# A change to a kernel

A Trainium2 kernel in raw Bass. Each change is traced through the code before it is run; then its result is given, and at the end why.

## The inputs

From the reference program:

~~~python
D_MODEL = 1024
BATCH = 1
SEQ = 256
DEPTH = 1
DEC_BATCH = 8
DEC_SEQ = 8
PAST_LEN = 2048
PAGE_SIZE = 128
D_CONV = D_MODEL // 2
CONV_WIDTH = 3
D_POOL = D_MODEL // 2
POOL_WINDOWS = (2, 4, 8, 16)
N_POOL_GROUPS = len(POOL_WINDOWS)
POOL_GROUP = D_POOL // N_POOL_GROUPS
POOL_HIST = max(POOL_WINDOWS) - 1
D_IN_PROJ = 3 * D_CONV + D_POOL + 2 * D_MODEL
SPLITS = [D_CONV, 2 * D_CONV, 3 * D_CONV, 3 * D_CONV + D_POOL, 3 * D_CONV + D_POOL + D_MODEL]
N_EXPERTS = 32
TOP_K = 4
D_EXPERT = D_MODEL
SWIGLU_LIMIT = 7.0
SWIGLU_ALPHA = 1.702
MOE_BLOCK = 128
LN_EPS = 1e-5
DEEPNORM_ALPHA = (2 * DEPTH) ** 0.25
DEEPNORM_BETA = (8 * DEPTH) ** -0.25
kernel_name = "hybrid_conv_pool_moe_decode_step"
_drawn_inputs = setup_inputs
def setup_inputs(seed: int = 0) -> dict:
    key = jax.random.key(seed)
    ks = jax.random.split(key, 26)
    def nrm(k, shape, scale):
        return jax.random.normal(k, shape, jnp.float32) * scale
    L, D, E, F = DEPTH, D_MODEL, N_EXPERTS, D_EXPERT
    return {
        "x_prompt": nrm(ks[0], (BATCH, SEQ, D), 1.0),
        "x_sample": nrm(ks[1], (DEC_BATCH, DEC_SEQ, D), 1.0),
        "c_prompt": nrm(ks[2], (BATCH, D), 1.0),
        "c_sample": nrm(ks[3], (DEC_BATCH, D), 1.0),
        "state_conv": nrm(ks[4], (L, DEC_BATCH, CONV_WIDTH - 1, D_CONV), 1.0),
        "state_pool": nrm(ks[5], (L, DEC_BATCH, POOL_HIST, D_POOL), 1.0),
        "w_ada": nrm(ks[6], (L, D, 6 * D), 0.5 * D ** -0.5),
        "b_ada": nrm(ks[7], (L, 6 * D), 0.02),
        "w_in": nrm(ks[8], (L, D, D_IN_PROJ), D ** -0.5),
        "conv_w": nrm(ks[9], (L, CONV_WIDTH, D_CONV), CONV_WIDTH ** -0.5),
        "w_out_a": nrm(ks[10], (L, D_CONV, D), D_CONV ** -0.5),
        "w_pool": nrm(ks[11], (L, N_POOL_GROUPS, POOL_GROUP, POOL_GROUP), POOL_GROUP ** -0.5),
        "ls_pool": 1.0 + nrm(ks[12], (L, D_POOL), 0.02),
        "w_out_b": nrm(ks[13], (L, D_POOL, D), D_POOL ** -0.5),
        "w_o": nrm(ks[14], (L, D, D), DEEPNORM_BETA * D ** -0.5),
        "ln1_g": 1.0 + nrm(ks[15], (L, D), 0.02),
        "ln1_b": nrm(ks[16], (L, D), 0.02),
        "w_router": nrm(ks[17], (L, D, E), D ** -0.5),
        "b_router": nrm(ks[18], (L, E), 0.01),
        "w_up": nrm(ks[19], (L, E, D, 2 * F), D ** -0.5),
        "b_up": nrm(ks[20], (L, E, 2 * F), 0.02),
        "w_down": nrm(ks[21], (L, E, F, D), DEEPNORM_BETA * F ** -0.5),
        "b_down": nrm(ks[22], (L, E, D), 0.02),
        "ln2_g": 1.0 + nrm(ks[23], (L, D), 0.02),
        "ln2_b": nrm(ks[24], (L, D), 0.02),
    }
def setup_inputs(seed=0):
    import zlib
    import numpy as np
    out = dict(_drawn_inputs(seed))
    spreads = {}
    factors = {'ls_pool': 33.834,
     'b_router': 26.016,
     'b_up': 26.596,
     'b_down': 42.538,
     'ln2_g': 24.454,
     'ln2_b': 23.958,
     'ln1_g': 2.679,
     'state_conv': 4.571,
     'ln1_b': 5.989}
    for name, (base, spread) in spreads.items():
        noise = np.random.default_rng([zlib.crc32(name.encode()), seed]).standard_normal(out[name].shape)
        drawn = base * np.exp(spread * noise) if base else spread * noise
        out[name] = __import__('jax').numpy.asarray(drawn.astype(out[name].dtype))
    for name, factor in factors.items():
        out[name] = (out[name] * factor).astype(out[name].dtype)
    return out
~~~

## The kernel

This version passes the check below. Parts that the changes do not touch are left out, as marked.

~~~python
from contextlib import ExitStack
import numpy as np
import concourse.bass as bass
from concourse import mybir
F32R = mybir.dt.float32r
F32 = mybir.dt.float32
BF16 = mybir.dt.bfloat16
I32 = mybir.dt.int32
U32 = mybir.dt.uint32
ALU = mybir.AluOpType
ACT = mybir.ActivationFunctionType
AX_X = mybir.AxisListType.X
P = 128
D = 1024
DC = 512
KC = D // P
NP_TOK = 256
NSEQ, TSEQ = 8, 8
NS_TOK = NSEQ * TSEQ
NT = NP_TOK + NS_TOK
ROWS = (P, P, NS_TOK)
NC_ROWS = 1 + NSEQ
HIST_C, HIST_P = 2, 15
WINDOWS = (2, 4, 8, 16)
E = 32
TOPK = 4
SLOTS = 64
# ... lines 28 to 33 left out
C_SEL = C_INV + 4 * HIST_P
# ... lines 35 to 38 left out
RING = 6
CH = 4096
UP_CHUNKS, DOWN_CHUNKS = 4, 4
EXPERT_CHUNKS = UP_CHUNKS + DOWN_CHUNKS
FRONT_CHUNKS = 24
ADA_N = ((0, 1, 2, 3), (7, 9, 11, 13), (15, 17, 19, 21))
# ... lines 45 to 54 stand in the diff
PROJ = [f"proj{4 * m4 + j}" for m4 in IN_ORDER for j in range(4)]
PROJ[28:28] = [f"pool{g}" for g in range(4)] + list(STATES)
LATE = (
    [f"out_a{m}" for m in range(8)] + [f"out_b{m}" for m in range(8)]
# ... lines 59 to 61 left out
FRONT = (
    [(name, n % 8) for n, name in enumerate(EARLY)]
    + [("ada1", 7), ("ada2", 7)]
    + [(name, (n + 6) % 7) for n, name in enumerate(PROJ)]
    + [(name, n % 8) for n, name in enumerate(LATE)]
)
FRONT.insert(FRONT.index(("o11", 4)) + 1, ("o12", 7))
# ... lines 69 to 78 left out
def front_place(name):
    bank = dict(FRONT)[name]
    return bank, in_bank(bank).index(name)
def front_uses(bank):
    return len(in_bank(bank))
def program(nc, a, o):
    ctx = ExitStack()
    with ctx:
        def sb(name, shape, dt=F32):
            return ctx.enter_context(nc.sbuf_tensor(name, shape, dt))
        def sem(name):
            return ctx.enter_context(nc.semaphore(name))
        start = -(-nc.sbuf_base // 32) * 32
        ring = sb("ring", [P, RING, CH])
        front = sb("front", [P, 18720])
        hx = sb("hx", [P, 3, D])
        parts_home = sb("parts_home", [P, 4 * D])
# ... lines 96 to 99 left out
        mod_rows = nc.dram_tensor("mod_rows", [NC_ROWS, 6 * D], F32)
        bank = [ctx.enter_context(nc.psum_tensor(f"bank{b}", [P, 512], F32)) for b in range(8)]
        def region(t, at, *shape):
            n = int(np.prod(shape))
            v = t[:, at:at + n]
            if len(shape) == 2:
                return v.rearrange("p (a b) -> p a b", a=shape[0])
            if len(shape) == 3:
                return v.rearrange("p (a b c) -> p a b c", a=shape[0], b=shape[1])
            return v
# ... lines 110 to 119 left out
        inv_count = region(const, C_INV, 4, HIST_P)
        slot_of_row = const[:, C_SLOT:C_BF]
        u_T = region(front, 0, KC, NT)
        ring_parts = nc.alloc_sbuf_tensor_at("ring_parts", [P, RING, CH], F32R, offset=start)
        u_low = nc.alloc_sbuf_tensor_at("u_low", [P, KC, NT], F32R, offset=start + 4 * RING * CH)
        u_high = nc.alloc_sbuf_tensor_at("u_high", [P, KC, NT], F32R, offset=start + 4 * (RING * CH + 18720))
        b_T = region(front, 2560, 4, NT)
        c_T = region(front, 3840, 4, NT)
        z_p = region(front, 5120, 4, HIST_C + NP_TOK)
        z_s = region(front, 6152, 4, NSEQ, HIST_C + TSEQ)
        pool_p = region(front, 6472, 4, HIST_P + NP_TOK)
        pool_s = region(front, 7556, 4, NSEQ, HIST_P + TSEQ)
        diff_T = region(front, 8292, 4, NT)
        y_in_T = region(front, 9572, 4, NT)
        yg_T = region(front, 10852, 4, NT)
        ga_T = region(front, 12132, KC, NT)
        gb_T = region(front, 14692, KC, NT)
        sum_p = region(front, 17252, 2, HIST_P + NP_TOK)
        sum_s = region(front, 17800, 2, NSEQ, HIST_P + TSEQ)
        keep_s = region(front, 18168, 4, NSEQ, HIST_C)
        keep_ps = region(front, 18232, 4, NSEQ, HIST_P)
        c_rows = region(front, 12132, D)
        chan_rows = region(front, 13156, P)
        conv_hist = region(front, 10852, DC)
# ... lines 144 to 147 left out
        out_rows = region(parts_home, 0, 3, D)
        tail_rows = region(front, 0, 4 * D)
        norm2_pairs = region(front, 4 * D, 2, 512)
        share = region(front, 8292, 2, 512)
        sg_c = region(small, 0, KC, NC_ROWS)
        sc_T = region(small, 72, KC, NC_ROWS)
# ... lines 154 to 160 stand in the diff
        hot = region(front, 6144, NT)
        S_first = region(front, 7952, 3, SLOTS)
        S = region(front, 6472, 3 * SLOTS // 2).bitcast(BF16).rearrange("p (t s) -> p t s", t=3)
# ... lines 164 to 176 left out
        Y = region(front, 14180, 6, 512)
        route_rows = region(front, 17934, 2, 3, 4 * E)
        chosen = region(front, 17934, 3 * TOPK * E).rearrange("p (t k e) -> p t k e", t=3, k=TOPK)
        onehot_T = nc.alloc_sbuf_tensor_at("onehot_T", [P, 3 * P], F32R, offset=start + 4 * (RING * CH + 6664))
        O_parts = nc.alloc_sbuf_tensor_at("O_parts", [P, 2, 512], F32R, offset=start + 4 * (RING * CH + 11368))
# ... lines 182 to 185 left out
        stats = region(front, 17252, 12)
# ... lines 187 to 189 left out
        ln_rows = region(front, 10852, D)
        ab_rows = region(front, 8292, D)
# ... lines 192 to 207 left out
        bank_free = [sem(f"bank_free{b}") for b in range(8)]
        chunk_landed = [sem(f"chunk_landed{s}") for s in range(RING)]
        chunk_used = [sem(f"chunk_used{s}") for s in range(RING)]
# ... lines 211 to 223 left out
        bias_landed = sem("bias_landed")
# ... lines 225 to 230 left out
        conv_ready = sem("conv_ready")
# ... lines 232 to 236 left out
        var_ready = sem("var_ready")
        w_high_ready = sem("w_high_ready")
        w_low_ready = sem("w_low_ready")
# ... lines 240 to 245 stand in the diff
        sqrt_ready = sem("sqrt_ready")
        scale2_landed = [sem("scale2_prompt_landed"), sem("scale2_sample_landed")]
        sqrt_table = sem("sqrt_table")
# ... lines 249 to 254 left out
        exp_ready = sem("exp_ready")
        mask_ready = sem("mask_ready")
        rounds_ready = sem("rounds_ready")
# ... lines 258 to 264 stand in the diff
        rank_rows_ready = sem("rank_rows_ready")
        cleared = sem("cleared")
        sums_cleared = sem("sums_cleared")
# ... lines 268 to 285 left out
        def front_slot(n):
            return FRONT_SLOT[n]
        def in_slot(n):
            return [m for m in range(n + 1) if front_slot(m) == front_slot(n)]
        def landed_by(n):
            return 16 * len([m for m in in_slot(n) if m != IN_N[0]])
        def last_in_slot(s):
            return max(n for n in range(FRONT_CHUNKS) if front_slot(n) == s)
        def expert_chunk_at(c):
            if c < UP_CHUNKS:
                return ring[:, EXPERT_SLOT[c], :]
            s, half = divmod(c - UP_CHUNKS, 2)
            return ring[:, EXPERT_SLOT[UP_CHUNKS + s], half * 2048:(half + 1) * 2048]
        def last_result(n):
            if n in (3, 13, 21):
                return f"ada{(3, 13, 21).index(n)}"
            if n in IN_N:
                return f"proj{4 * IN_ORDER[IN_N.index(n)] + 3}"
            return {OUTA_N: "out_a7", OUTB_N: "out_b7", O_N[1]: "o12"}.get(n)
        def wait_chunk_read(eng, n):
            if last_result(n) is None:
                eng.wait_ge(chunk_used[front_slot(n)], len([m for m in in_slot(n) if last_result(m) is None]))
            else:
                wait_full(eng, last_result(n))
        LAST_PROJ = f"proj{4 * IN_ORDER[7] + 3}"
        def wait_full(eng, name):
            b, n = front_place(name)
            eng.wait_ge(bank_full[b], n + 1)
            return bank[b]
        def wait_read(eng, name):
            b, n = front_place(name)
            eng.wait_ge(bank_free[b], n + 1)
        @block.sync
        def _(sp):
            w_ada = a["w_ada"][0].rearrange("(k p) n -> p k n", p=P)
# ... lines 321 to 328 stand in the diff
                sp.dma_start(dst, src).then_inc(chunk_landed[s], 16)
            def ada_chunk(third, i):
                front_chunk(ADA_N[third][i], w_ada[:, 2 * i:2 * i + 2, third * 2048:(third + 1) * 2048], (2, 2048))
            def in_chunk(i):
                m = IN_ORDER[i]
                front_chunk(IN_N[i], w_in[:, :, m * 512:(m + 1) * 512], (8, 512))
            def x_rows_in():
                sp.dma_start(hx[:, 0:2, :], a["x_prompt"][0].rearrange("(t p) d -> p t d", p=P)).then_inc(x_landed, 16)
                sp.dma_start(hx[0:NS_TOK, 2, :], a["x_sample"].rearrange("s t d -> (s t) d")).then_inc(x_landed, 16)
            def store_mod(n):
                wait_read(sp, f"ada{n}")
                for q in range(4):
                    sp.dma_start(mod_rows[:, n * 2048 + q * 512:n * 2048 + (q + 1) * 512],
                                 mod[32 * q:32 * q + NC_ROWS, n, :]).then_inc(mod_stored, 16)
            sp.dma_start(const[:, 0:C_ONE], a["const"][:, 0:C_ONE]).then_inc(const_landed, 16)
            sp.dma_start(c_rows[0:1, :], a["c_prompt"]).then_inc(rows_landed, 16)
            sp.dma_start(c_rows[1:NC_ROWS, :], a["c_sample"]).then_inc(rows_landed, 16)
            sp.dma_start(chan_rows[0:12, :], a["conv_w"][0].rearrange("j (b i) -> (j b) i", i=P)).then_inc(rows_landed, 16)
            sp.dma_start(chan_rows[12:16, :], a["ls_pool"][0].rearrange("(b i) -> b i", i=P)).then_inc(rows_landed, 16)
            x_rows_in()
            ada_chunk(0, 0)
            sp.wait_ge(ones_ready, 1)
            sp.dma_start(b_ada_rows[0:4, :, :], a["b_ada"][0].rearrange("(n q m) -> q n m", n=3, q=4)).then_inc(bada_landed, 16)
            for i in (1, 2, 3):
                ada_chunk(0, i)
            sp.dma_start(conv_hist[0:NSEQ * HIST_C, :], a["state_conv"][0].rearrange("s t d -> (s t) d")).then_inc(hist_landed, 16)
            sp.dma_start(pool_hist[0:NSEQ * HIST_P, :], a["state_pool"][0].rearrange("s t d -> (s t) d")).then_inc(hist_landed, 16)
            w_first = w_in[:, :, IN_ORDER[0] * 512:(IN_ORDER[0] + 1) * 512]
            first = ring[:, front_slot(IN_N[0]), :].rearrange("p (a b) -> p a b", a=8)
            for i in range(4):
                sp.dma_start(first[:, 2 * i:2 * i + 2, :], w_first[:, 2 * i:2 * i + 2, :]).then_inc(first_in_landed[i], 16)
            sp.dma_start(const[:, C_ONE:], a["const"][:, C_ONE:]).then_inc(tables_landed, 16)
# ... lines 361 to 371 left out
            front_chunk(OUTA_N, a["w_out_a"][0].rearrange("(k p) n -> p k n", p=P), (4, D))
            ada_chunk(2, 2)
            front_chunk(OUTB_N, a["w_out_b"][0].rearrange("(k p) n -> p k n", p=P), (4, D))
            ada_chunk(2, 3)
            def o_chunk(i):
                front_chunk(O_N[i], a["w_o"][0, i * 512:(i + 1) * 512, :].rearrange("(k p) n -> p k n", p=P), (4, D))
            o_chunk(0)
            for r in ROW_SLOT:
                wait_chunk_read(sp, last_in_slot(r))
            store_mod(2)
            def mod_for_tokens(at, to, prompt_landed, sample_landed):
                lo, hi = at - 2 * D, to - 2 * D
                sp.dma_start(ring[:, ROW_SLOT[0], lo:hi], mod_rows[0, at:to].partition_broadcast(P)).then_inc(prompt_landed, 16)
                for s in range(NSEQ):
                    sp.dma_start(ring[TSEQ * s:TSEQ * (s + 1), ROW_SLOT[1], lo:hi],
                                 mod_rows[1 + s, at:to].partition_broadcast(TSEQ)).then_inc(sample_landed, 16)
            sp.dma_start(ring[:, ROW_SLOT[0], 3 * D:], a["ln1_g"][0].partition_broadcast(P)).then_inc(norm1_landed, 16)
            sp.dma_start(ring[:, ROW_SLOT[1], 3 * D:], a["ln1_b"][0].partition_broadcast(P)).then_inc(norm1_landed, 16)
            mod_for_tokens(2 * D, 4 * D, norm1_landed, norm1_landed)
            sp.wait_ge(mod_stored, 16 * 8)
            mod_for_tokens(4 * D, 5 * D, scale2_landed[0], scale2_landed[1])
            wait_full(sp, LAST_PROJ)
            x_rows_in()
            o_chunk(1)
            def expert_chunk(c, e):
# ... lines 397 to 399 left out
                    src = a["w_down"][0].rearrange("e (m p b) n -> p e m (b n)", m=DOWN_CHUNKS, p=P)[:, e, c - UP_CHUNKS]
                sp.dma_start(expert_chunk_at(c), src).then_inc(expert_landed[c], 16)
            for c in range(EXPERT_CHUNKS):
# ... lines 403 to 408 stand in the diff
            sp.wait_ge(table_ready, 1)
            ends_with = {UP_CHUNKS - 1: B_UP[1], EXPERT_CHUNKS - 1: B_DOWN}
            def store_outputs():
                outs = (o["y_p"][0, 0:P], o["y_p"][0, P:2 * P])
                for t in range(2):
                    sp.wait_ge(y_ready, t + 1)
                    sp.dma_start(outs[t], out_rows[:, t, :]).then_inc(y_stored, 16)
                sp.wait_ge(y_ready, 3)
                y_s = o["y_s"].rearrange("s t d -> (s t) d")
                for h in range(2):
                    sp.dma_start(y_s[:, h * 512:(h + 1) * 512], out_rows[NS_TOK * h:NS_TOK * (h + 1), 2, 0:512]).then_inc(y_stored, 16)
                sp.wait_ge(y_stored, 16 * 4)
            with sp.Fori(1, E) as e:
                rounds_done = sp.value_load(table[0:1, bass.ds(e + 127, 1)], min_val=1, max_val=52)
                for c in range(EXPERT_CHUNKS):
                    if c in ends_with:
                        sp.wait_ge(bank_full[ends_with[c]], rounds_done + front_uses(ends_with[c]))
                    else:
                        sp.wait_ge(expert_used[c], rounds_done)
                    expert_chunk(c, e)
            store_outputs()
# ... lines 430 to 442 stand in the diff
                    (o["pool_p"][0, 0], 15, 2), (o["pool_s"][0].rearrange("s t d -> (s t) d"), 120, 3))
            for dst, n, i in rows:
                pool.dma_start(dst, state_rows[0:n, i, :]).then_inc(out_stored, 16)
            wait_full(pool, "pool3")
# ... lines 447 to 469 stand in the diff
            pool.wait_ge(v_ready, 6)
            pool.memset(onehot_T[:, :].bitcast(F32), 0.0).then_inc(cleared, 1)
            pool.wait_ge(bank_full[B_X], front_uses(B_X) + 1)
            pool.wait_ge(route_ready, 1)
            pool.wait_ge(O_low_ready, 2)
            for t, q in RESTS:
# ... lines 476 to 482 stand in the diff
            for i, t in enumerate(TILE_ORDER):
                r = ROWS[t]
# ... lines 485 to 493 left out
            pool.dma_start(tail_rows[:, 0:D], mod_rows[0, 5 * D:].partition_broadcast(P)).then_inc(tail_landed, 16)
            for s in range(NSEQ):
                pool.dma_start(tail_rows[TSEQ * s:TSEQ * (s + 1), D:2 * D],
                               mod_rows[1 + s, 5 * D:].partition_broadcast(TSEQ)).then_inc(tail_landed, 16)
            pool.dma_start(tail_rows[:, 2 * D:3 * D], a["ln2_g"][0].partition_broadcast(P)).then_inc(tail_landed, 16)
            pool.dma_start(tail_rows[:, 3 * D:], a["ln2_b"][0].partition_broadcast(P)).then_inc(tail_landed, 16)
            pool.wait_ge(out_stored, 16 * 4)
        @block.tensor
        def _(pe):
            mm = nc.tensor.matmul
            def take(name):
                b, n = front_place(name)
                if n:
                    pe.wait_ge(bank_free[b], n)
                return bank[b]
            def done(name, ins):
                ins.then_inc(bank_full[front_place(name)[0]], 1)
            def chunk(n):
                s = front_slot(n)
                pe.wait_ge(chunk_landed[s], landed_by(n))
                return ring[:, s, :]
# ... lines 515 to 520 left out
            done("c_T", last)
            ps = take("chan_T")
            done("chan_T", nc.tensor.transpose(ps[:, 0:16], chan_rows[0:16, :], ident[0:16, 0:16]))
            def ada(third, i):
                ps = take(f"ada{third}") if i == 0 else bank[front_place(f"ada{third}")[0]]
# ... lines 526 to 534 left out
                if i < 3:
                    last.then_inc(chunk_used[front_slot(ADA_N[third][i])], 1)
# ... lines 537 to 576 left out
            def proj(i, m4):
                low = ring_parts[:, front_slot(IN_N[i]), :].rearrange("p (k m) -> p k m", k=KC)
                high = ring_parts[:, HIGH_SLOT[i % 2], :].rearrange("p (k m) -> p k m", k=KC)
                blocks = [take(f"proj{4 * m4 + j}") for j in range(4)]
                def pass_over(j, w, u, k, start=False, stop=False):
                    return mm(blocks[j][:, 0:NT], w[:, k, j * P:(j + 1) * P], u[:, k, :], start=start, stop=stop)
                for j in range(4):
                    for k in range(KC):
                        if j == 0 and k % 2 == 0:
                            pe.wait_ge(w_high_ready, 4 * (i - 1) + k // 2 + 1)
                        if i == 1 and j == 0:
                            pe.wait_ge(u_high_ready, k + 1)
                        pass_over(j, high, u_high, k, start=k == 0)
                for j in range(4):
                    for k in range(KC):
                        if i == 1 and j == 0:
                            pe.wait_ge(u_low_ready, k + 1)
                        pass_over(j, high, u_low, k)
                for j in range(4):
                    for k in range(KC):
                        if j == 0 and k % 2 == 0:
                            pe.wait_ge(w_low_ready, 4 * (i - 1) + k // 2 + 1)
                        last = pass_over(j, low, u_high, k, stop=k == KC - 1)
                    done(f"proj{4 * m4 + j}", last)
            def pool_and_states():
                pe.wait_ge(pool_w_landed, 16)
                for g in range(4):
                    pe.wait_ge(diff_ready, g + 1)
                    ps = take(f"pool{g}")
                    done(f"pool{g}", mm(ps[:, 0:NT], w_pool[:, g, :], diff_T[:, g, :], start=True, stop=True))
                pe.wait_ge(keep_ready, 2)
                pieces = (("state_cp", 2, lambda b: z_p[:, b, NP_TOK:]),
                          ("state_cs", 16, lambda b: keep_s[:, b, :, :].rearrange("p s t -> p (s t)")),
                          ("state_pp", 15, lambda b: pool_p[:, b, NP_TOK:]),
                          ("state_ps", 120, lambda b: keep_ps[:, b, :, :].rearrange("p s t -> p (s t)")))
                for name, r, piece in pieces:
# ... lines 613 to 615 left out
                    done(name, last)
            proj_plain(IN_ORDER[0])
            ada(1, 0)
            for i in range(1, 8):
                proj(i, IN_ORDER[i])
# ... lines 621 to 637 stand in the diff
                    ps = take(f"o{t}{i}")
                    for k in range(KC):
                        if t == 0 and i == 0:
                            wait_read(pe, f"out_b{k}")
                        last = mm(ps[:, 0:to - at], ga_T[:, k, t * P:(t + 1) * P], wo[k // 4][:, k % 4, at:to],
                                  start=k == 0, stop=k == KC - 1)
                        if t == 1 and to == D and k == 3:
                            last.then_inc(chunk_used[front_slot(O_N[0])], 1)
                    done(f"o{t}{i}", last)
            o_prompt(0, ((0, 512), (512, 1024)))
            ps = take("o2")
            for k in range(KC):
                for h in range(2):
                    last = mm(ps[64 * h:64 * h + 64, :], ga_T[:, k, 2 * P:NT], wo[k // 4][:, k % 4, h * 512:(h + 1) * 512],
                              start=k == 0, stop=k == KC - 1)
            done("o2", last)
            o_prompt(1, LAST_PIECES)
            def v_transposes(t):
                r = ROWS[t]
                for half in range(2):
                    pe.wait_ge(v_ready, 2 * TILE_ORDER.index(t) + half + 1)
# ... lines 659 to 662 left out
                    done(f"v_T{t}{half}", last)
            def logits(t):
                ps = take(f"logits{t}")
                for k in range(KC):
                    if k % 4 == 0:
                        wait_read(pe, f"v_T{t}{k // 4}")
                    last = mm(ps[0:ROWS[t], 0:E], v_T[:, k, t * P:t * P + ROWS[t]], w_router[:, k, :],
                              start=k == 0, stop=k == KC - 1)
                done(f"logits{t}", last)
# ... lines 672 to 675 left out
            def gather(n, x_rows_read):
# ... lines 677 to 679 left out
                for i, (t, at, r) in enumerate(GATHER):
                    for h in range(2):
                        last = mm(bank[B_X][64 * h:64 * h + 64, :], S[0:r, t, :], v_parts[0:r, at, h * 512:(h + 1) * 512],
# ... lines 683 to 703 left out
            done("counts", last)
            def route_transposes(name, i):
# ... lines 706 to 709 left out
                done(name, last)
            def first_gather(t):
                for h in range(2):
                    last = mm(bank[B_X][64 * h:64 * h + 64, :], S_first[0:ROWS[t], t, :], V[0:ROWS[t], t, h * 512:(h + 1) * 512],
# ... lines 714 to 720 left out
            done("bounds", mm(ps[0:E, 0:1], tri_incl[0:E, :], rounds[0:E, :], start=True, stop=True))
# ... lines 722 to 724 left out
            mm(ps[0:1, 0:NROUND], ones[0:E, 0:1], passed[0:E, :], start=True, stop=True)
            mm(ps[0:1, NROUND:2 * NROUND], rounds[0:E, :], passed[0:E, :], start=True, stop=True)
            done("table", mm(ps[0:1, 2 * NROUND:2 * NROUND + E], rounds[0:E, :], tri_incl[0:E, :], start=True, stop=True))
# ... lines 728 to 736 left out
            def token_rows(n):
                pe.wait_ge(route_ready, 1)
                for i, b in ((0, B_T), (1, B_XT)):
                    mm(bank[b][:, 0:NT], up_sel[0:3 * E, :], route_parts.rearrange("p (i t) -> p i t", i=2)[0:3 * E, i, :],
                       start=True, stop=True).then_inc(bank_full[b], 1)
            def combine(n, t):
                if t == 0:
                    pe.wait_ge(onehot_ready, n + 1)
                for h in range(2):
                    b = B_C[h]
                    if t == 0:
# ... lines 748 to 754 stand in the diff
                e = pe.value_load(table[0:1, bass.ds(g, 1)], min_val=0, max_val=E - 1)
                for j in range(2):
                    b = B_UP[j]
                    pe.wait_ge(bank_free[b], g + front_uses(b))
                    if j == 0:
                        pe.wait_ge(sel_ready, g + 1)
                    for h in range(2):
                        at = j * 512 + h * 256
                        mm(bank[b][64 * h:64 * h + 64, :], up_sel[:, 0:SLOTS],
                           b_up_parts.rearrange("p (g m) -> p g m", g=2)[:, :, at:at + 256], start=True, stop=False)
                def up(c, b, j):
                    w = expert_chunk_at(c)[:, b * 2048:(b + 1) * 2048].rearrange("p (g m) -> p g m", g=2)
                    for h in range(2):
                        at = j * 512 + h * 256
                        last = mm(bank[B_UP[j]][64 * h:64 * h + 64, :], x_T[:, (c % 2) * 2 + b, 64 * (c // 2):64 * (c // 2) + 64],
                                  w[:, :, at:at + 256], start=False, stop=c == UP_CHUNKS - 1 and b == 1)
# ... lines 771 to 796 left out
                for m in range(DOWN_CHUNKS):
                    j, hh = divmod(m, 2)
                    pe.wait_ge(expert_landed[UP_CHUNKS + m], e * 16 + 16)
                    for b in range(2):
                        for h in range(2):
                            last = mm(bank[B_DOWN][64 * h:64 * h + 64, :], act_T[:, 2 * j + b, 64 * hh:64 * hh + 64],
# ... lines 803 to 809 left out
            pe.wait_ge(bank_free[B_C[0]], front_uses(B_C[0]) + PER_ROUND[B_C[0]] * G + 2)
            for h in range(2):
                last = mm(bank[B_C[0]][NS_TOK * h:NS_TOK * (h + 1), :], onehot_T[:, 2 * P:NT].bitcast(F32),
# ... lines 813 to 815 left out
        def _(act):
            AF = nc.scalar.activation
            def free(name, ins):
                ins.then_inc(bank_free[front_place(name)[0]], 1)
            ps = wait_full(act, "c_T")
            AF(sg_c, ps[:, 0:KC * NC_ROWS].rearrange("p (k b) -> p k b", k=KC), ACT.Sigmoid).then_inc(c_sig_ready, 1)
            def high_of_u(k):
                act.wait_ge(u_prompt_ready, k + 1)
# ... lines 824 to 830 stand in the diff
                act.wait_ge(chunk_landed[s], landed_by(n))
                for q in range(4):
                    part = slice(q * 1024, (q + 1) * 1024)
                    AF(ring_parts[:, HIGH_SLOT[i % 2], part], ring[:, s, part], ACT.Copy).then_inc(w_high_ready, 1)
            for k in range(KC):
                ps = wait_full(act, f"x_T{k}")
                free(f"x_T{k}", AF(u_T[:, k, :], ps[:, 0:NT], ACT.Copy))
            wait_read(act, "mod_T")
            for k in range(KC):
                q, blk = divmod(k, 4)
                wait_read(act, f"x_T{k}")
                AF(u_T[:, k, 0:NP_TOK], u_T[:, k, 0:NP_TOK], ACT.Identity, bias=mod_T[:, blk, 32 * q:32 * q + 1],
# ... lines 843 to 845 left out
            def mod_copy(third):
                ps = wait_full(act, f"ada{third}")
                free(f"ada{third}", AF(mod[:, third, :], ps[:, :], ACT.Copy))
            split_high(1)
            for i, m4 in enumerate(IN_ORDER):
                for m in range(4 * m4, 4 * m4 + 4):
                    ps = wait_full(act, f"proj{m}")
                    if m4 == 0:
                        free(f"proj{m}", AF(b_T[:, m, :], ps[:, 0:NT], ACT.Copy))
                    elif m4 == 1:
                        free(f"proj{m}", AF(c_T[:, m - 4, :], ps[:, 0:NT], ACT.Copy))
# ... lines 857 to 863 stand in the diff
                if i == 6:
# ... lines 865 to 870 stand in the diff
                act.wait_ge(var_ready, n + 1)
                AF(rstd[0:r, :], aggr[0:r, 1:2], ACT.Sqrt).then_inc(sqrt_ready, 1)
            def norm_row(n, row):
# ... lines 874 to 876 left out
            def vT_copy(t):
                r = ROWS[t]
                for half in range(2):
                    ps = wait_full(act, f"v_T{t}{half}")[:, :].rearrange("p (k t) -> p k t", k=4)
                    free(f"v_T{t}{half}", AF(v_T[:, 4 * half:4 * half + 4, t * P:t * P + r], ps[:, :, 0:r], ACT.Copy))
            def part_of_v(t, q):
                r = ROWS[t]
                if q:
                    act.wait_ge(v_rest_ready, RESTS.index((t, q - 1)) + 1)
                else:
                    act.wait_ge(v_ready, 2 * TILE_ORDER.index(t) + 2)
                if (t, q) == (2, 1):
                    AF(v_parts[NS_TOK:P, PART_AT[t][0], :], V[0:r, t, :], ACT.Copy)
                AF(v_parts[0:r, PART_AT[t][q], :], V[0:r, t, :], ACT.Copy).then_inc(v_part_ready, 1)
# ... lines 891 to 894 left out
            AF(ln_rows[0:NS_TOK, 512:], ps[64:P, :], ACT.Copy).then_inc(o2_moved, 1)
# ... lines 896 to 899 left out
            AF(Y[:, 1:6, :], zero.unsqueeze(2).to_broadcast([P, 5, 512]), ACT.Copy).then_inc(sums_cleared, 1)
# ... lines 901 to 905 left out
            AF(Y[:, 0, :], zero.to_broadcast([P, 512]), ACT.Copy).then_inc(sums_cleared, 1)
            def high_of_result(src):
                for h in range(2):
                    rows = slice(64 * h, 64 * h + 64)
                    AF(O_parts[rows, h, :], src[rows, :], ACT.Copy).then_inc(O_high_ready, 1)
# ... lines 911 to 917 left out
            def x_copy(n):
                act.wait_ge(bank_full[B_X], front_uses(B_X) + n + 1)
                AF(x_rows[:, :], bank[B_X][:, :], ACT.Copy).then_inc(x_rows_ready, 1)
            def xT_copy(n):
                act.wait_ge(bank_full[B_XT], front_uses(B_XT) + 2 * n + 1)
                AF(x_T[:, :, :], bank[B_XT][:, :].rearrange("p (q s) -> p q s", q=4), ACT.Copy).then_inc(xT_ready, 1)
# ... lines 924 to 929 left out
            AF(onehot_T[:, 0:NT], ps[:, 0:NT], ACT.Copy).then_inc(gate_high_ready, 1)
# ... lines 931 to 937 left out
            with act.Fori(0, G) as g:
# ... lines 939 to 943 left out
                AF(act_T[:, :, :], bank[B_T][:, :].rearrange("p (q s) -> p q s", q=4), ACT.Copy).then_inc(actT_ready, 1)
# ... lines 945 to 952 left out
            AF(tail_rows[NS_TOK:P, D:D + 512], tail_rows[0:NS_TOK, D + 512:2 * D], ACT.Copy).then_inc(pairs_ready, 1)
            for i in range(2):
                at = (2 + i) * D
                AF(norm2_pairs[0:NS_TOK, i, :], tail_rows[0:NS_TOK, at:at + 512], ACT.Copy).then_inc(pairs_ready, 1)
                AF(norm2_pairs[NS_TOK:P, i, :], tail_rows[NS_TOK:P, at + 512:at + D], ACT.Copy).then_inc(pairs_ready, 1)
# ... lines 958 to 964 left out
        def _(dve):
# ... lines 966 to 969 left out
            def step(ins):
                steps[0] += 1
                ins.then_inc(step_sem[0], 1)
                dve.wait_ge(step_sem[0], origin[0] + steps[0])
            def signal(ins, sem, value):
                ins.then_inc(sem, 1)
                dve.wait_ge(sem, value)
            def free(name, ins):
                b, n = front_place(name)
                signal(ins, bank_free[b], n + 1)
            TS, TT, STT = v.tensor_scalar, v.tensor_tensor, v.scalar_tensor_tensor
# ... lines 981 to 1003 left out
            free("pool_hist_T", v.tensor_copy(pool_s[:, :, :, 0:HIST_P], ps[:, 0:480].rearrange("p (b s t) -> p b s t", b=4, s=NSEQ)))
            for k in range(KC):
# ... lines 1006 to 1010 left out
                signal(TT(u_low[:, k, :], u_T[:, k, :], u_high[:, k, :].bitcast(F32), ALU.subtract), u_low_ready, k + 1)
            for b in range(4):
                ps = wait_full(dve, f"proj{8 + b}")
                wait_read(dve, f"proj{4 + b}")
                step(TT(z_p[:, b, HIST_C:], ps[:, 0:NP_TOK], c_T[:, b, 0:NP_TOK], ALU.mult))
                free(f"proj{8 + b}", TT(z_s[:, b, :, HIST_C:], by_seq(ps[:, NP_TOK:NT]), by_seq(c_T[:, b, NP_TOK:]), ALU.mult))
            for b in range(4):
                ps = wait_full(dve, f"proj{12 + b}")
                step(v.tensor_copy(pool_p[:, b, HIST_P:], ps[:, 0:NP_TOK]))
                free(f"proj{12 + b}", v.tensor_copy(pool_s[:, b, :, HIST_P:], by_seq(ps[:, NP_TOK:NT])))
            signal(v.tensor_copy(keep_s, z_s[:, :, :, TSEQ:]), keep_ready, 1)
            signal(v.tensor_copy(keep_ps, pool_s[:, :, :, TSEQ:]), keep_ready, 2)
            dve.wait_ge(tables_landed, 16)
            for g, w in enumerate(WINDOWS):
                src_p, src_s = pool_p[:, g, :], pool_s[:, g, :, :]
                reach, n = 1, 0
                while reach < w:
                    dp, ds_ = sum_p[:, n % 2, :], sum_s[:, n % 2, :, :]
                    lo = 2 * reach - 1
                    step(TT(dp[:, lo:], src_p[:, lo:], src_p[:, lo - reach:HIST_P + NP_TOK - reach], ALU.add))
                    step(TT(ds_[:, :, lo:], src_s[:, :, lo:], src_s[:, :, lo - reach:HIST_P + TSEQ - reach], ALU.add))
                    src_p, src_s = dp, ds_
                    reach, n = 2 * reach, n + 1
                step(STT(diff_T[:, g, 0:NP_TOK], src_p[:, HIST_P:], 1.0 / w, pool_p[:, g, HIST_P:], ALU.mult, ALU.subtract))
                step(TT(diff_T[:, g, 0:HIST_P], src_p[:, HIST_P:2 * HIST_P], inv_count[:, g, :], ALU.mult))
                step(TT(diff_T[:, g, 0:HIST_P], diff_T[:, g, 0:HIST_P], pool_p[:, g, HIST_P:2 * HIST_P], ALU.subtract))
                signal(STT(by_seq(diff_T[:, g, NP_TOK:]), src_s[:, :, HIST_P:], 1.0 / w, pool_s[:, g, :, HIST_P:],
                           ALU.mult, ALU.subtract), diff_ready, g + 1)
            for b in range(4):
                wait_read(dve, f"proj{b}")
                yp, ys = y_in_T[:, b, 0:NP_TOK], by_seq(y_in_T[:, b, NP_TOK:])
                tap = lambda j: chan[:, 4 * j + b:4 * j + b + 1]
                step(TS(yp, z_p[:, b, 0:NP_TOK], tap(0), None, ALU.mult))
                step(TS(ys, z_s[:, b, :, 0:TSEQ], tap(0), None, ALU.mult))
                for j in (1, 2):
                    step(STT(yp, z_p[:, b, j:j + NP_TOK], tap(j), yp, ALU.mult, ALU.add))
                    step(STT(ys, z_s[:, b, :, j:j + TSEQ], tap(j), ys, ALU.mult, ALU.add))
# ... lines 1048 to 1054 stand in the diff
                vec, r = rows_of(2 * i), (P, NS_TOK)[i]
                tmp = ab_rows[0:r, :]
                step(STT(tmp, vec[:, 2, :], 1.0, ring[0:r, ROW_SLOT[1], 3 * D:], ALU.add, ALU.mult))
                step(TT(vec[:, 1, :], vec[:, 1, :], tmp, ALU.add))
                step(STT(vec[:, 2, :], vec[:, 2, :], 1.0, ring[0:r, ROW_SLOT[0], 3 * D:], ALU.add, ALU.mult))
            for m in range(KC):
                ps = wait_full(dve, f"out_a{m}")
                wait_read(dve, f"proj{16 + m}")
                free(f"out_a{m}", TT(ga_T[:, m, :], ga_T[:, m, :], ps[:, 0:NT], ALU.mult))
            for m in range(KC):
                ps = wait_full(dve, f"out_b{m}")
                wait_read(dve, f"proj{24 + m}")
                step(TT(gb_T[:, m, :], gb_T[:, m, :], ps[:, 0:NT], ALU.mult))
                free(f"out_b{m}", TT(ga_T[:, m, :], ga_T[:, m, :], gb_T[:, m, :], ALU.add))
            normed = [0]
            def normalise(r, meanwhile=lambda: None, of=stats):
                step(v.bn_aggr(aggr[0:r, :], of[0:r, :]))
                normed[0] += 1
                signal(TS(aggr[0:r, 1:2], aggr[0:r, 1:2], EPS, None, ALU.add), var_ready, normed[0])
# ... lines 1074 to 1077 left out
                step(TS(rstd2[0:r, :], rstd2[0:r, :], -0.5, 1.5, ALU.mult, ALU.add))
                step(TT(rstd[0:r, :], rstd[0:r, :], rstd2[0:r, :], ALU.mult))
            def shift_for_act(r):
                signal(STT(shift[0:r, :], aggr[0:r, 0:1], -1.0, rstd[0:r, :], ALU.mult, ALU.mult), rstd_ready, normed[0])
            def residual(t, h):
                r, half = ROWS[t], slice(h * 512, (h + 1) * 512)
                gate1, gated_o = rows_of(t)[:, 0, half], ln_rows[0:r, half]
                if t == 0:
                    ps = wait_full(dve, f"o{t}{h}")
                    free(f"o{t}{h}", TT(gated_o, ps[0:r, :], gate1, ALU.mult))
                elif h == 0:
                    ps = wait_full(dve, "o2")
                    free("o2", TT(gated_o, ps[0:r, :], gate1, ALU.mult))
                else:
                    dve.wait_ge(o2_moved, 1)
                    step(TT(gated_o, gated_o, gate1, ALU.mult))
                step(STT(hx[0:r, t, half], hx[0:r, t, half], ALPHA, gated_o, ALU.mult, ALU.add))
                step(v.bn_stats(stats[0:r, 6 * h:6 * h + 6], hx[0:r, t, half]))
            def v_rows(t):
                i, r, vec = TILE_ORDER.index(t), ROWS[t], rows_of(t)
# ... lines 1098 to 1157 left out
            for i in range(2, MAXR):
                ins = STT(rounds[0:E, :], count[0:E, :], float(i * SLOTS), rounds[0:E, :], ALU.is_gt, ALU.add)
# ... lines 1160 to 1169 left out
            def low_of_result(n, src):
                for h in range(2):
                    rows, other = slice(64 * h, 64 * h + 64), slice(64 - 64 * h, 128 - 64 * h)
# ... lines 1173 to 1188 left out
            for at in (32, 96):
                low, raw = onehot_T[at:at + E, 0:NT], route_T[at:at + E, 1, :]
                high = onehot_T[at:at + E, 0:NT].bitcast(F32)
                step(TT(low, raw, high, ALU.subtract)) if at == 32 else signal(TT(low, raw, high, ALU.subtract), onehot_ready, 1)
            parts = route_parts.rearrange("p (i t) -> p i t", i=2)
# ... lines 1194 to 1216 left out
            def gate_and_add_h(t):
                r = ROWS[t]
                rows = Y[0:r, 2 * t:2 * t + 2, :].rearrange("p h d -> p (h d)")
# ... lines 1220 to 1339 left out
~~~

## The check

Each version is built for the chip and then run in the instruction-level simulator with its race detector on. The run must end, and the outputs must be finite and agree with the reference within bounds. A version can fail by a data race, a semaphore race, a deadlock, NaN or inf, wrong values, a read of memory that it has not written, or a refusal by the build. The simulator fills memory that was never written with NaN and refuses most reads of bytes that still belong to an earlier tile.

## Change 1, to the kernel above

~~~diff
--- before.py
+++ after.py
@@ -45,10 +45,11 @@
 IN_N = (4, 5, 6, 8, 10, 12, 14, 16)
 OUTA_N, OUTB_N = 18, 20
 O_N = (22, 23)
-FRONT_SLOT = (0, 1, 2, 3, 4, 5, 0, 1, 4, 1, 5, 1, 0, 1, 4, 1, 5, 1, 0, 1, 4, 1, 2, 3)
+SPLIT_N = IN_N + (OUTA_N, OUTB_N)
+FRONT_SLOT = (0, 1, 2, 3, 4, 5, 0, 1, 4, 1, 5, 1, 0, 1, 4, 1, 5, 1, 0, 1, 4, 1, 2, 0)
 HIGH_SLOT = (2, 3)
 ROW_SLOT = (5, 1)
-EXPERT_SLOT = (0, 4, 2, 3, 5, 1)
+EXPERT_SLOT = (3, 4, 2, 0, 5, 1)
 IN_ORDER = (1, 2, 0, 3, 4, 5, 6, 7)
 EARLY = ["c_T", "chan_T"] + [f"x_T{k}" for k in range(KC)] + ["ada0", "conv_hist_T", "mod_T", "pool_hist_T"]
 STATES = ("state_cp", "state_cs", "state_pp", "state_ps")
@@ -154,7 +155,9 @@
         chan = region(small, 144, 16)
         state_rows = region(parts_home, 2048, 4, DC)
         V = region(front, 0, 3, D)
-        b_up_rows = region(front, 3072, 2 * D)
+        b_up_rows = region(front, 6144, 2 * D)
+        y_parts = [[nc.alloc_sbuf_tensor_at(f"{name}_{part}", [P, 4, NT], F32R, offset=start + 4 * (RING * CH + at))
+                    for part, at in (("high", high), ("low", low))] for name, high, low in (("y_in", 8292, 9572), ("yg", 2560, 10852))]
         norm1_rows = region(front, 3072, 2, D)
         b_up_parts = region(front, 5120, D).bitcast(BF16)
         v_T = region(front, 8292, KC, NT)
@@ -240,6 +243,11 @@
         u_high_ready = sem("u_high_ready")
         u_low_ready = sem("u_low_ready")
         u_read = sem("u_read")
+        y_high_ready = sem("y_high_ready")
+        y_low_ready = sem("y_low_ready")
+        yg_ready = sem("yg_ready")
+        b_up_sub = sem("b_up_sub")
+        b_up_copied = sem("b_up_copied")
         u_prompt_ready = sem("u_prompt_ready")
         u_sample_ready = sem("u_sample_ready")
         ones_ready = sem("ones_ready")
@@ -258,7 +266,6 @@
         passed_ready = sem("passed_ready")
         table_ready = sem("table_ready")
         parts_step = sem("parts_step")
-        b_up_ready = sem("b_up_ready")
         b_down_landed = sem("b_down_landed")
         softmax_ready = sem("softmax_ready")
         S_first_ready = sem("S_first_ready")
@@ -321,8 +328,8 @@
             w_in = a["w_in"][0].rearrange("(k p) n -> p k n", p=P)
             def front_chunk(n, src, shape):
                 s = front_slot(n)
-                if n in O_N:
-                    wait_chunk_read(sp, IN_N[6 + O_N.index(n)])
+                if n == O_N[0]:
+                    wait_full(sp, "out_a7")
                 if len(in_slot(n)) > 1:
                     wait_chunk_read(sp, in_slot(n)[-2])
                 dst = ring[:, s, :].rearrange("p (a b) -> p a b", a=shape[0])
@@ -403,6 +410,8 @@
                 s = EXPERT_SLOT[c if c < UP_CHUNKS else UP_CHUNKS + (c - UP_CHUNKS) // 2]
                 if s in ROW_SLOT:
                     sp.wait_ge(v_ready, 6)
+                elif s == HIGH_SLOT[1]:
+                    wait_full(sp, "out_b7")
                 else:
                     wait_chunk_read(sp, last_in_slot(s))
                 expert_chunk(c, 0)
@@ -430,13 +439,15 @@
         @block.gpsimd
         def _(pool):
             pool.dma_start(w_pool, a["w_pool"][0].rearrange("g c d -> c g d")).then_inc(pool_w_landed, 16)
-            for i in range(1, 8):
-                slot = front_slot(IN_N[i])
+            def low_of_weights(i):
+                slot = front_slot(SPLIT_N[i])
                 for q in range(4):
                     pool.wait_ge(w_high_ready, 4 * (i - 1) + q + 1)
                     part = slice(q * 1024, (q + 1) * 1024)
                     pool.tensor_tensor(ring_parts[:, slot, part], ring[:, slot, part],
                                        ring_parts[:, HIGH_SLOT[i % 2], part].bitcast(F32), ALU.subtract).then_inc(w_low_ready, 1)
+            for i in range(1, 9):
+                low_of_weights(i)
             for name in ("state_cp", "state_cs", "state_pp", "state_ps"):
                 wait_read(pool, name)
             rows = ((o["conv_p"][0, 0], 2, 0), (o["conv_s"][0].rearrange("s t d -> (s t) d"), 16, 1),
@@ -447,23 +458,14 @@
             pool.dma_start(w_router, a["w_router"][0].rearrange("(k p) e -> p k e", p=P)).then_inc(router_landed, 16)
             pool.dma_start(b_router, a["b_router"][0].partition_broadcast(P)).then_inc(router_landed, 16)
             wait_full(pool, "state_ps")
-            pool.wait_ge(conv_ready, 4)
             for q in range(3):
                 pool.dma_start(b_up_rows[32 * q:32 * q + E, :], a["b_up"][0]).then_inc(bias_landed, 16)
-            done = [0]
-            def part(ins):
-                done[0] += 1
-                ins.then_inc(parts_step, 1)
-                pool.wait_ge(parts_step, done[0])
-            part(pool.memset(b_up_parts, 0.0))
-            pool.wait_ge(bias_landed, 48)
-            part(pool.tensor_copy(b_up_parts[0:96, :], b_up_rows[0:96, :]))
-            for q in (1, 2):
+            pool.memset(b_up_parts, 0.0).then_inc(b_up_sub, 1)
+            low_of_weights(9)
+            for n, q in enumerate((1, 2, 2)):
                 rows, parts = b_up_rows[32 * q:32 * q + E, :], b_up_parts[32 * q:32 * q + E, :]
-                for i in range(q):
-                    part(pool.tensor_tensor(rows, rows, parts, ALU.subtract))
-                    part(pool.tensor_copy(parts, rows))
-            pool.memset(b_up_rows[0:1, 0:1], 0.0).then_inc(b_up_ready, 1)
+                pool.wait_ge(b_up_copied, (1, 1, 3)[n])
+                pool.tensor_tensor(rows, rows, parts, ALU.subtract).then_inc(b_up_sub, 1)
             wait_full(pool, "o12")
             for i in range(4):
                 pool.dma_start(b_down_raw[32 * i:32 * i + E, :], a["b_down"][0][:, (i // 2) * 512:(i // 2 + 1) * 512]).then_inc(b_down_landed, 16)
@@ -476,7 +478,7 @@
                 r = ROWS[t]
                 pool.wait_ge(v_part_ready, PARTS.index((t, q)) + 1)
                 pool.tensor_tensor(V[0:r, t, :], V[0:r, t, :], v_parts[0:r, PART_AT[t][q], :], ALU.subtract).then_inc(v_rest_ready, 1)
-            pool.wait_ge(b_up_ready, 1)
+            pool.wait_ge(b_up_copied, 4)
             pool.dma_start(norm1_rows[:, 0, :], a["ln1_g"][0].partition_broadcast(P)).then_inc(norm1_again, 16)
             pool.dma_start(norm1_rows[:, 1, :], a["ln1_b"][0].partition_broadcast(P)).then_inc(norm1_again, 16)
             pool.wait_ge(norm1_again, 32)
@@ -621,17 +623,22 @@
                 ada(*divmod(i + 4, 4))
                 if i == 6:
                     pool_and_states()
-            def out(name, w, y, ms):
-                for m in ms:
+            def out(i, name, y):
+                weights = lambda slot: ring_parts[:, slot, :].rearrange("p (k m) -> p k m", k=4)
+                high, low = weights(HIGH_SLOT[i % 2]), weights(front_slot(SPLIT_N[i]))
+                pe.wait_ge(w_high_ready, 4 * i)
+                pe.wait_ge(y_low_ready, 4 * (i - 7))
+                passes = ((high, y[0]), (high, y[1]), (low, y[0]))
+                for m in range(8):
                     ps = take(f"{name}{m}")
-                    for k in range(4):
-                        last = mm(ps[:, 0:NT], w[:, k, m * P:(m + 1) * P], y[:, k, :], start=k == 0, stop=k == 3)
+                    for n, (w, rhs) in enumerate(passes):
+                        for k in range(4):
+                            if m == 0 and n == 2:
+                                pe.wait_ge(w_low_ready, 4 * (i - 1) + k + 1)
+                            last = mm(ps[:, 0:NT], w[:, k, m * P:(m + 1) * P], rhs[:, k, :], start=n == 0 and k == 0, stop=n == 2 and k == 3)
                     done(f"{name}{m}", last)
-            pe.wait_ge(conv_ready, 4)
-            out("out_a", chunk(OUTA_N).rearrange("p (k m) -> p k m", k=4), y_in_T, range(8))
-            for g in range(4):
-                wait_read(pe, f"pool{g}")
-            out("out_b", chunk(OUTB_N).rearrange("p (k m) -> p k m", k=4), yg_T, range(8))
+            out(8, "out_a", y_parts[0])
+            out(9, "out_b", y_parts[1])
             wo = [chunk(n).rearrange("p (k m) -> p k m", k=4) for n in O_N]
             def o_prompt(t, pieces):
                 for i, (at, to) in enumerate(pieces):
@@ -748,7 +755,7 @@
                         pe.wait_ge(O_low_ready, 2 * n + h + 1)
                     pe.wait_ge(bank_free[b], front_uses(b) + PER_ROUND[b] * n + t)
                     mm(bank[b][:, :], onehot_T[:, t * P:(t + 1) * P], O_parts[:, h, :], start=True, stop=True).then_inc(bank_full[b], 1)
-            pe.wait_ge(b_up_ready, 1)
+            pe.wait_ge(b_up_copied, 4)
             for b in (B_T, B_DOWN):
                 wait_read(pe, in_bank(b)[-1])
             with pe.Fori(0, G) as g:
@@ -824,7 +831,7 @@
                 act.wait_ge(u_sample_ready, k + 1)
                 AF(u_high[:, k, :], u_T[:, k, :], ACT.Copy).then_inc(u_high_ready, 1)
             def split_high(i):
-                n = IN_N[i]
+                n = SPLIT_N[i]
                 s = front_slot(n)
                 if i <= 2:
                     wait_chunk_read(act, HIGH_SLOT[i % 2])
@@ -857,7 +864,7 @@
                     elif m4 >= 4:
                         dst = ga_T if m < 24 else gb_T
                         free(f"proj{m}", AF(dst[:, (m - 16) % 8, :], ps[:, 0:NT], ACT.Sigmoid))
-                if i + 2 < 8:
+                if i + 2 < 10:
                     split_high(i + 2)
                 if i in (3, 7):
                     mod_copy(i // 4 + 1)
@@ -865,6 +872,19 @@
                     for n, (name, r) in enumerate(zip(STATES, (2, 16, 15, 120))):
                         ps = wait_full(act, name)
                         free(name, AF(state_rows[0:r, n, :], ps[0:r, :], ACT.Copy))
+                    wait_full(act, "pool3")
+                    for k in range(4):
+                        act.wait_ge(conv_ready, k + 1)
+                        AF(y_parts[0][0][:, k, :], y_in_T[:, k, :], ACT.Copy).then_inc(y_high_ready, 1)
+                    for k in range(4):
+                        act.wait_ge(yg_ready, k + 1)
+                        AF(y_parts[1][0][:, k, :], yg_T[:, k, :], ACT.Copy).then_inc(y_high_ready, 1)
+            act.wait_ge(bias_landed, 48)
+            act.wait_ge(b_up_sub, 1)
+            AF(b_up_parts[0:3 * E, :], b_up_rows[0:3 * E, :], ACT.Copy).then_inc(b_up_copied, 1)
+            for n, q in enumerate((1, 2, 2)):
+                act.wait_ge(b_up_sub, n + 2)
+                AF(b_up_parts[32 * q:32 * q + E, :], b_up_rows[32 * q:32 * q + E, :], ACT.Copy).then_inc(b_up_copied, 1)
             def root(n, r):
                 if n:
                     act.wait_ge(row_normed, n)
@@ -1048,7 +1068,13 @@
                 signal(TT(y_in_T[:, b, :], y_in_T[:, b, :], b_T[:, b, :], ALU.mult), conv_ready, b + 1)
             for g in range(4):
                 ps = wait_full(dve, f"pool{g}")
-                free(f"pool{g}", TS(yg_T[:, g, :], ps[:, 0:NT], chan[:, 12 + g:13 + g], None, ALU.mult))
+                b, n = front_place(f"pool{g}")
+                signal(TS(yg_T[:, g, :], ps[:, 0:NT], chan[:, 12 + g:13 + g], None, ALU.mult), bank_free[b], n + 1)
+                signal(v.memset(stats[0:1, 0:1], 0.0), yg_ready, g + 1)
+            for n, (y, (high, low)) in enumerate(zip((y_in_T, yg_T), y_parts)):
+                for k in range(4):
+                    dve.wait_ge(y_high_ready, 4 * n + k + 1)
+                    signal(TT(low[:, k, :], y[:, k, :], high[:, k, :].bitcast(F32), ALU.subtract), y_low_ready, 4 * n + k + 1)
             rows_of = lambda t: ring[0:ROWS[t], ROW_SLOT[t // 2], 0:3 * D].rearrange("p (i d) -> p i d", i=3)
             def gain_and_offset(i):
                 dve.wait_ge(scale2_landed[i], (16, 16 * NSEQ)[i])
~~~

### Trace

1. Hunks in diff order.
- Constants: `SPLIT_N` adds chunks 18 and 20 to the split list; chunk 23 moves from slot 3 to slot 0; `EXPERT_SLOT` becomes (3,4,2,0,5,1).
- Regions: `b_up_rows` moves to front 6144..8192; four F32R `y_parts` tensors appear at 8292, 9572, 2560 and 10852, 1280 columns each.
- Semaphores: five added, `b_up_ready` removed.
- SP: chunk 22 waits for `out_a7`; an expert chunk in slot 3 waits for `out_b7`.
- Pool: `low_of_weights` for 1..9; the `conv_ready` wait and the old b_up chain go; three subtractions remain; norm1 waits for `b_up_copied` 4.
- PE: `out` becomes three F32R passes; the round loop waits for `b_up_copied` 4.
- ACT: splits 8 and 9, high copies of y, four b_up copies.
- DVE: `yg_ready` memsets and eight low subtractions.

2. Slots. SPLIT_N[8]=18 has slot 0 and high slot 2; SPLIT_N[9]=20 has slot 4 and high slot 3. ACT runs `split_high(8)` in trip i=6 after `wait_full` on all four blocks of proj(6). Those were the last readers of high slot 2, and their low pass waited on Pool's reads too. `split_high(9)` stands the same way after proj(7). In the first trip i=0, `split_high(2)` keeps its `wait_chunk_read`. Raw chunk 18 lands after chunk 12's last result, and chunk 20 after chunk 14's. No overwrite is early.

3. Counts. Splits 1..9 give `w_high_ready` 36. PE for i=8 waits 32 and for i=9 waits 36. Low quarters: i=8, `4 * (i - 1) + k + 1` is 29..32; i=9 is 33..36. Quarter q covers columns q*1024..., exactly row block k of the (4,1024) view. `y_low_ready` is awaited at 4 and then 8; DVE signals 1..8. All match.

4. Chunk 22 in slot 2: `wait_full(sp, "out_a7")` covers the high weights of split 8, and Pool's read of them comes before through `w_low_ready`. `in_slot(22)`=[2,22], so `chunk_used[2]`>=1, and PE waits for 32 landed. Chunk 23: `in_slot`=[0,6,12,18,23]; `last_result(18)` is out_a7; PE waits for 80. Five DMAs make 80.

5. Experts. c=0, slot 3: `wait_full(sp, "out_b7")`, the last reader of split 9's high part. Without that branch `last_in_slot(3)`=3 would have waited only for ada0. c=1, slot 4: chunk 20, hence out_b7. c=2, slot 2: `chunk_used[2]`>=2, raised by O's k==3 matmul in the last piece. c=3, slot 0: chunk 23, hence o12. Slots 5 and 1 keep `v_ready` 6. `expert_chunk_at` uses the same table, so PE reads the matching slots.

6. Does `b_up_rows` at 6144..8192 overwrite live data once `conv_ready` is dropped? It covers z_p's last 8 columns (z_p ends at 6152), z_s 6152..6472, pool_p up to 7556 and most of pool_s. DVE's convolution reads z_p and z_s. Pool waits for pool3 and state_ps before the DMAs. In PROJ, pool0 is n=28, bank (28+6)%7=6; state_ps is n=35, bank 41%7=6. So state_ps takes the bank after pool0 is freed. That free comes from DVE's yg multiply, behind all four `conv_ready` signals, each completed by its own wait. The take itself is in the left-out lines 613 to 615; the bank plan needs it, since state_ps would otherwise overwrite pool0.

7. The other readers: state_cp reads z_p columns 6150..6152 for b=3, state_pp reads pool_p, and state_ps follows both on PE, where the Trainium skill's TensorE page states matmuls complete in program order. The pooling reads and both keep copies precede the convolution on DVE. The b_up_parts memset at 5120..6144 rests on the same chain. The dropped wait was implied.

8. The b_up chain. Memset makes sub=1; three DMAs make bias_landed=48; ACT copies 96 partitions, copied=1. Pool q=1 waits 1, sub=2; ACT copies, copied=2. Pool q=2 waits 1, sub=3; ACT copied=3. Pool q=2 waits 3, sub=4; ACT copied=4. The residual is taken once for q=1 and twice for q=2, as before. Each semaphore has a single incrementing engine. Pool's second q=2 subtraction reads rows of its own earlier one, with a wait through ACT between them. ACT's fp32-to-bf16 copy is into SBUF, so the PSUM narrow-write rule does not apply. The later regions hot, S and S_first follow routing, which needs ACT's v_T copies, queued after these copies.

9. y_in parts. High at 8292..9572 replaces diff_T; ACT waits for pool3 full, so PE's four diff reads are done. Low overlays y_in_T; DVE waits for `y_high_ready` k+1 before overwriting block k. Does `ab_rows`, 8292..9316, destroy the high part? `gain_and_offset` waits for `scale2_landed`, whose DMAs SP issues after chunk 22, itself behind out_a7. That closes it.

10. yg parts. High at 2560..3840 replaces b_T, last read by the convolution multiply; `yg_ready` comes later on DVE. u_low ends at 8*320=2560, so proj(7) is untouched. V's tile 2 (2048..3072) and norm1_rows (3072..5120) overlap the high part; both are written after o results, hence after out_b. Low is yg_T in place; ln_rows at 10852 is first written after an o result. c_T starts at 3840.

11. The DVE memset at stats[0,0] is column 17252, in dead sum_p scratch just past gb_T's end (14692+2560). It follows a completed TS. The bank_free target remains n+1.

12. Deadlock? ACT trip 6 frees proj(6), splits 8, frees the states, then waits for pool3, conv and yg. PE issues pool_and_states before proj(7), and DVE needs nothing later from ACT before yg_ready 4. state_ps needs pool0's free only. proj(7) takes banks 0..3 from pool1, pool2, pool3 and state_cp, all freed. Split 8 needs chunk 18, which needs proj(5). Pool's low 8 stands before its state waits, and split 8 stands before ACT's state copies. Low 9 waits for split 9 in ACT trip 7, and ACT then waits for bias and sub, which Pool supplies. SP blocked on out_a7 has already issued chunks 18..21. The up-front `chunk(23)` on PE comes after out_b and needs out_a7, LAST_PROJ, row-slot releases, ACT's read of ada2 and the `mod_stored` wait. No cycle.

13. Legality. All operands of the new matmuls are F32R, N=320 within a bank, fp32 output; producers write into F32R tensors. Pool touches SBUF only. The new tensors start on 16-byte multiples, and three of them are not on 32-byte multiples (8292*4=33168). The Trainium skill's SBUF page asks only for element-size alignment; whether the allocator wants more is not shown. Lines 485 to 493 could use the removed `part`; they are left out.

14. Forecast: no fault follows from the printed lines. The riskiest new access is the bias DMA over z_s and pool_s without `conv_ready`; `wait_full(pool, "state_ps")`, through bank 6 and pool0's free, closes it. The version is expected to pass.

Verdict before the run: it passes the check (chance of passing: 82 in 100).

### Result

The version was refused by the build.

~~~text
AssertionError: SBUF tensor y_in_high_52 offset=147984 not aligned to 32
  line 1363, in kernel: program(nc, a, o)
  line 159, in program: y_parts = [[nc.alloc_sbuf_tensor_at(f"{name}_{part}", [P, 4, NT], F32R, offset=start + 4 * (RING * CH + at))
~~~

## Trying a fix

Step 13 named it without deciding it: 8292 * 4 = 33168 is 16 modulo 32; line 159's y_in_high gets offset=147984. The low tensors at 9572 and 10852 share the remainder; 2560 does not. Views into one aligned F32R overlay of front keep all four addresses; shifted tensors would not.

~~~diff
--- before.py
+++ after.py
@@ -157,6 +157,6 @@
         V = region(front, 0, 3, D)
         b_up_rows = region(front, 6144, 2 * D)
-        y_parts = [[nc.alloc_sbuf_tensor_at(f"{name}_{part}", [P, 4, NT], F32R, offset=start + 4 * (RING * CH + at))
-                    for part, at in (("high", high), ("low", low))] for name, high, low in (("y_in", 8292, 9572), ("yg", 2560, 10852))]
+        y_home = nc.alloc_sbuf_tensor_at("y_home", [P, 18720], F32R, offset=start + 4 * RING * CH)
+        y_parts = [[region(y_home, at, 4, NT) for at in pair] for pair in ((8292, 9572), (2560, 10852))]
         norm1_rows = region(front, 3072, 2, D)
         b_up_parts = region(front, 5120, D).bitcast(BF16)
~~~

The overlay begins at start + 4 * RING * CH, a multiple of 32, and `region` cuts the four views at the addresses the change chose, so the refusal should go. The overlay has the extent of front and takes no new space; counts and order stay. What the refusal may have hidden is a use of the removed `part` or of `parts_step` in lines left out, or a race around the moved `b_up_rows`. Passing remains likely. Chance of passing: 80 in 100.

The patched version failed with a data race.

~~~text
RaceCondition: Serialization hazard (Pool instruction with Q7 core 2 reading SBUF partitions 32-47 then Pool instruction with Q7 core 0 reading SBUF partitions 32-47): the earlier instruction is Pool instruction #52 and engine Pool is only synchronized with Pool instructions through #48 when the current instruction issues; two Q7 cores both reading, or both writing, the same 16 SBUF partitions at the same time can corrupt data and hang the Pool engine (seen on trn2 hardware). Make the Pool engine wait for the earlier instruction's completion before it issues the current one.
Earlier instruction:
I-339 :  PL TensorTensor wait:S[w_high_ready]>=36 out=[dt.float32r@ring_parts_49_set+19456:[[24576, 128], [1, 1024]]] in=[dt.float32@ring_set+19456:[[24576, 128], [1, 1024]], dt.float32@ring_parts_49_set+15360:[[24576, 128], [1, 1024]]] op=AluOpType.subtract  update:S[w_low_ready]++1
[cut]
~~~

### A second try, on top of the first

The first fault is gone: the build accepts the overlay, and the race it hid now shows. I-339, instruction #52, is the last quarter of `low_of_weights(9)`: 128 partitions from 0, so core 2 reads 32-47. The current instruction is cut off; it follows as the q = 1 subtraction on `b_up_rows[32:64]`, where core 0 reads 32-47. Its wait for `b_up_copied` 1 reaches back only through the memset's `b_up_sub`, hence #48; #49 to #52 are the four quarters. The change set this off by putting `low_of_weights(9)` before subtractions that start at partitions 32 and 64. Pool must wait for `w_low_ready` 36 between them. Between the subtractions each 16 partitions keep their core; before the later `onehot_T` memset, ACT's `b_up_sub` wait reaches Pool through DVE's `v_ready`.

~~~diff
--- before.py
+++ after.py
@@ -463,4 +463,5 @@
             pool.memset(b_up_parts, 0.0).then_inc(b_up_sub, 1)
             low_of_weights(9)
+            pool.wait_ge(w_low_ready, 36)
             for n, q in enumerate((1, 2, 2)):
                 rows, parts = b_up_rows[32 * q:32 * q + E, :], b_up_parts[32 * q:32 * q + E, :]
~~~

Nine splits of four quarters make 36, only Pool raises `w_low_ready`, and nothing raises it afterwards, so the wait proves #52 complete. It cannot deadlock: the quarters need only `w_high_ready` 36, which ACT raises before its b_up waits. A further fault may be hidden, chiefly in the reused columns of `b_up_rows` or in the lines left out, where a use of `part` no longer threatens since the build now gets through. Passing is likely. Chance of passing: 82 in 100.

The patched version passed the check.

The run confirms that the overlay and the added wait together pass; the check runs in the simulator, not on a chip. The patch cures the fault. It gives up only the chance of overlap between the last quarters and the b_up subtractions. The second try's ordering before the `onehot_T` memset rests partly on left-out lines of DVE.

## Why change 1 failed

A tensor placed with `alloc_sbuf_tensor_at`, as this kernel calls it, must start on a multiple of 32 bytes, by the build's own message. Before the change the columns 8292, 9572 and 10852 were, in the printed lines, only starts of `region` slices of `front`, which allocate nothing.

The second rule concerns Pool: cores count from an operand's start partition, as the race message shows with core 2 and then core 0 on partitions 32-47, and consecutive instructions are no barrier between cores, as the Trainium skill's GPSIMD page states. Earlier, `part` waited after every b_up compute instruction but the last memset.

On a chip. The build refuses this version, so no program exists and nothing reaches a chip.

The trace in hindsight. Step 13 left the deciding point open. It saw that three tensors are not on 32-byte multiples, cited the element-size rule and left undecided whether the allocator wants more. The element-size rule is about the operand addresses that an instruction may access; the allocator has a rule of its own. The printed code pointed to the answer: `start = -(-nc.sbuf_base // 32) * 32` rounds to 32, and every older printed `alloc_sbuf_tensor_at` column (0, 18720, 6664, 11368) is a multiple of 8. Step 14 then wrote that no fault follows, with the misalignment unresolved.

Step 8 was also too quick. It followed the semaphores of the b_up chain and the data between its instructions, but did not compare the start partitions of the subtractions with those of `low_of_weights(9)` just before them. The two share no data, and that was not enough: the run raised a hazard between cores. The waits inside the chain stayed as they were, and the patched version passed with them.

To carry over. When a change gives a sliced region its own tensor through `alloc_sbuf_tensor_at`, take the full byte offset modulo 32, and compare it with the rounding of `start` and the offsets of the existing fixed-address tensors. Element alignment for operands does not answer the allocator's rule. When a change adds or reorders Pool compute instructions, or removes waits between them, compare the start partitions of operands whose partitions overlap, as well as their data.
